# A change to a kernel

A Trainium2 kernel in Tile. Each change is traced through the code before it is run; then its result is given, and at the end why.

## The inputs

From the reference program:

~~~python
D_MODEL = 1024
BATCH = 1
SEQ = 1024
DEPTH = 1
DEC_BATCH = 8
DEC_SEQ = 4
PAST_LEN = 8192
PAGE_SIZE = 128
D_MIX = 2 * D_MODEL
POOL_WIDTH = D_MIX // 4
POOL_WINDOWS = (2, 4, 8, 16)
POOL_GROUPS = len(POOL_WINDOWS)
POOL_GDIM = POOL_WIDTH // POOL_GROUPS
POOL_BUF = max(POOL_WINDOWS) - 1
SSD_WIDTH = D_MIX // 2
SSD_HEAD_DIM = 64
SSD_HEADS = SSD_WIDTH // SSD_HEAD_DIM
SSD_GROUPS = 2
SSD_HPG = SSD_HEADS // SSD_GROUPS
SSD_STATE = 128
SSD_CHUNK = 128
SSD_GN = SSD_GROUPS * SSD_STATE
SSD_CONV_DIM = SSD_WIDTH + 2 * SSD_GN
CONV_WIDTH = 4
LRU_WIDTH = D_MIX // 4
LRU_HEADS = 8
LRU_HDIM = LRU_WIDTH // LRU_HEADS
LRU_C = 8.0
N_MEM = 256
MEM_HEADS = 4
MEM_HDIM = D_MODEL // MEM_HEADS
D_FF = -(-8 * D_MODEL // (3 * 256)) * 256
EPS = 1e-6
OFF_POOL = 0
OFF_Z = OFF_POOL + POOL_WIDTH
OFF_XBC = OFF_Z + SSD_WIDTH
OFF_DT = OFF_XBC + SSD_CONV_DIM
OFF_GATE = OFF_DT + SSD_HEADS
OFF_LRU = OFF_GATE + LRU_WIDTH
N_IN = OFF_LRU + LRU_WIDTH
F32 = jnp.float32
~~~

The reference program's inputs, by name, type and shape:

~~~text
x_prompt: float32 [1, 1024, 1024]
x_sample: float32 [8, 4, 1024]
mem_prompt: float32 [1, 256, 1024]
state_pool: float32 [1, 8, 15, 512]
state_ssd_conv: float32 [1, 8, 3, 1536]
state_ssd: float32 [1, 8, 16, 64, 128]
state_lru_conv: float32 [1, 8, 3, 512]
state_lru: float32 [1, 8, 512]
cache_mem_k: float32 [1, 8, 256, 4, 256]
cache_mem_v: float32 [1, 8, 256, 4, 256]
norm_mix: float32 [1, 1024]
w_in: float32 [1, 1024, 4112]
pool_w: float32 [1, 4, 128, 128]
pool_scale: float32 [1, 512]
ssd_conv_w: float32 [1, 4, 1536]
ssd_conv_b: float32 [1, 1536]
ssd_dt_bias: float32 [1, 16]
ssd_a_log: float32 [1, 16]
ssd_d: float32 [1, 16]
ssd_norm: float32 [1, 1024]
lru_conv_w: float32 [1, 4, 512]
lru_conv_b: float32 [1, 512]
lru_wa: float32 [1, 8, 64, 64]
lru_ba: float32 [1, 8, 64]
lru_wx: float32 [1, 8, 64, 64]
lru_bx: float32 [1, 8, 64]
lru_lambda: float32 [1, 512]
w_out: float32 [1, 2048, 1024]
norm_mem: float32 [1, 1024]
w_mem_q: float32 [1, 1024, 1024]
w_mem_k: float32 [1, 1024, 1024]
w_mem_v: float32 [1, 1024, 1024]
w_mem_o: float32 [1, 1024, 1024]
norm_ffn: float32 [1, 1024]
w_ffn_gate: float32 [1, 1024, 2816]
w_ffn_up: float32 [1, 1024, 2816]
w_ffn_down: float32 [1, 2816, 1024]
norm_final: float32 [1024]
~~~

## The kernel

This version passes the check below. Parts that the changes do not touch are left out, as marked.

~~~python
import heapq
import itertools
from contextlib import ExitStack
import concourse.bass as bass
import concourse.tile as tile
from concourse import mybir
from concourse._compat import with_exitstack
F32 = mybir.dt.float32
F32R = mybir.dt.float32r
AF = mybir.ActivationFunctionType
OP = mybir.AluOpType
PSUM = bass.MemoryType.PSUM
P = 128
SEQ, NB, NS = 1024, 8, 4
ST = NB * NS
T = SEQ + ST
CW = 352
NCH = 3
LASTP = SEQ - 2 * CW
DM = 1024
KD = DM // P
FF = 2816
FT = FF // P
FGROUPS = ((0, 6), (6, 6), (12, 6), (18, 4))
POOL_WINDOWS = (2, 4, 8, 16)
EPS = 1e-6
NCK = SEQ // P
CY = 15 + CW
def _offsets():
    widths = dict(conv=16 * 5, pscale=4, gmix=8, gmem=8, gffn=8, gfin=8, gssd=8, dskip=8, alog=16, dtb=16,
                  lba=4, lbx=4, lam=4, lh0=32, sconv=288, lconv=96, icnt=64)
    out, at = {}, 0
    for k, w in widths.items():
        out[k] = (at, at + w)
        at += w
    return out, at
COFF, NCONST = _offsets()
MOFF = dict(tri=(0, 128), ident=(128, 256), tris=(256, 352), blk=(352, 448), bsel=(448, 456))
NMASK = 456
# ... lines 40 to 43 left out
NSMALL = _at
@with_exitstack
def hybrid_step(ctx, tc, xT, memT, consts_d, masks_d, wbd_d, poolw_d, spool_d, w_kv, w_xbc, w_dt, w_lg, w_pool, w_z, h0_d,
                w_out1, w_out2, w_q, kc_d, vc_d, w_o, w_gu, w_down,
                yT, ktT, vN, smallo, pssd, sssd):
    nc = tc.nc
    ctx.enter_context(tc.manual_schedule(engines={mybir.EngineType.PE}))
    cp = ctx.enter_context(tc.tile_pool(name="cp", bufs=1))
    wp = ctx.enter_context(tc.tile_pool(name="wp", bufs=2))
    sl = ctx.enter_context(tc.tile_pool(name="sl", bufs=28))
    ps = ctx.enter_context(tc.tile_pool(name="ps", bufs=4, space=PSUM))
    dr = ctx.enter_context(tc.tile_pool(name="dr", bufs=1, space=bass.MemoryType.DRAM))
    cnt = [0]
    def nm(s):
        cnt[0] += 1
        return f"{s}{cnt[0]}"
    def slot(dt=F32, name="s"):
        return sl.tile([P, T], dt, tag="slot", name=nm(name))
    now, queue = [0], []
    def spawn(gen):
        step(gen)
    def step(gen):
        n = next(gen, None)
        if n is not None:
            heapq.heappush(queue, (now[0] + n, next(order), gen))
    def tick():
        now[0] += 1
        while queue and queue[0][0] <= now[0]:
            step(heapq.heappop(queue)[2])
    def drain():
        while queue:
            tick()
    order = itertools.count()
    def mmps():
        return ps.tile([P, CW], F32, tag="mm", name=nm("mm"), bufs=4)
    def smps(shape=(P, 512), name="sm"):
        return ps.tile(list(shape), F32, tag="sm", name=nm(name), bufs=4)
    def load_split(src, n):
        hi = wp.tile([P, n], F32R, tag="whi", name=nm("whi"), bufs=2, padded_shape=[P, 1024])
        lo = wp.tile([P, n], F32R, tag="wlo", name=nm("wlo"), bufs=2, padded_shape=[P, 1024])
        split_into(src, n, hi, lo)
        return hi, lo
    def split_into(src, n, hi, lo):
        for a in range(0, n, 512):
            b = min(a + 512, n)
            raw = wp.tile([P, b - a], F32, tag="wraw", name=nm("wraw"), bufs=3, padded_shape=[P, 512])
            nc.sync.dma_start(raw, src[:, a:b])
            nc.scalar.activation(hi[:, a:b], raw, AF.Copy)
            nc.vector.tensor_tensor(lo[:, a:b], raw, hi[:, a:b].bitcast(F32), op=OP.subtract)
    def load_split_whole(src):
        raw = slot(name="kvw")[:, :DM]
        nc.sync.dma_start(raw, src)
        hi = wp.tile([P, DM], F32R, tag="whi", name=nm("whi"), bufs=2)
        lo = wp.tile([P, DM], F32R, tag="wlo", name=nm("wlo"), bufs=2)
        nc.scalar.activation(hi, raw, AF.Copy)
        nc.vector.tensor_tensor(lo, raw, hi.bitcast(F32), op=OP.subtract)
        return hi, lo
    def strips():
        lists = [(w_xbc[m], DM) for m in (8, 10, 0, 1, 2, 3, 9, 11, 4, 5, 6, 7)]
        lists += [(w_pool[g], DM) for g in range(4)]
        lists += [(w_lg[4 * j + t], DM) for t in range(4) for j in range(2)]
        lists += [(w_z[m], DM) for m in range(8)]
        lists += [(w_out2[m], DM) for m in range(8)] + [(w_out1[m], DM) for m in range(8)]
        lists += [(w_q[m], DM) for m in range(8)]
        lists += [(w_o[g, m], 512) for g in range(2) for m in range(8)]
        for f0, nf in FGROUPS:
            lists += [(w_gu[j, f], DM) for f in range(f0, f0 + nf) for j in range(2)]
            if f0 + nf < FT:
                lists += [(w_down[m, :, f0 * P:(f0 + nf) * P], nf * P) for m in range(8)]
        ahead = None
        for s, n in lists:
            w, ahead = ahead, load_split(s, n)
            if w is not None:
                yield w
        yield ahead
    weights = strips()
    def unit(out, w, xs, cols, kk):
        whi, wlo = w
        for k in range(kk):
            a, b = k * P, k * P + P
            xh, xl = xs[k]
            nc.tensor.matmul(out, whi[:, a:b], xh[:, cols], start=k == 0, stop=False)
            nc.tensor.matmul(out, whi[:, a:b], xl[:, cols], start=False, stop=False)
            nc.tensor.matmul(out, wlo[:, a:b], xh[:, cols], start=False, stop=k == kk - 1)
            if k == kk // 2 - 1:
                tick()
        tick()
    def ch(c):
        return slice(c * CW, (c + 1) * CW)
    cst = cp.tile([P, NCONST], F32, name="cst")
    msk = cp.tile([P, NMASK], F32, name="msk")
    ones = cp.tile([P, P], F32, name="ones")
    nc.vector.memset(ones, 1.0)
    def cc(name, i=None, n=1):
        a, b = COFF[name]
        return cst[:, a:b] if i is None else cst[:, a + i:a + i + n]
    def mk(name):
        a, b = MOFF[name]
        return msk[:, a:b]
    ident = mk("ident")
    tri = mk("tri")
    tris = mk("tris")[:ST]
    sp = ctx.enter_context(tc.tile_pool(name="sp", bufs=2))
    ready = [True] * NCH
    def rstd(c, acc, rbc, n0=0, n1=2):
        ready[c] = False
        yield n0
        pv = smps(name="pv")
        w = (P, P, CW - 2 * P)
        for t in range(3):
            nc.tensor.matmul(pv[:w[t], t:t + 1], acc[:, t * P:t * P + w[t]], ones[:, :1], start=True, stop=True)
        v = sp.tile([P, 3], F32, tag="nv", name=nm("nv"))
        r = sp.tile([P, 3], F32, tag="nr", name=nm("nr"))
        q = sp.tile([P, 3], F32, tag="nq", name=nm("nq"))
        nc.gpsimd.memset(v, 1.0)
        nc.vector.tensor_scalar(v[:, :2], pv[:, :2], 1.0 / DM, EPS, op0=OP.mult, op1=OP.add)
        nc.vector.tensor_scalar(v[:w[2], 2:], pv[:w[2], 2:3], 1.0 / DM, EPS, op0=OP.mult, op1=OP.add)
        nc.scalar.activation(q, v, AF.Sqrt)
        nc.vector.reciprocal(r, q)
        nc.vector.tensor_tensor(q, r, r, op=OP.mult)
        nc.vector.tensor_tensor(q, q, v, op=OP.mult)
        nc.vector.tensor_scalar(q, q, -0.5, 1.5, op0=OP.mult, op1=OP.add)
        nc.vector.tensor_tensor(r, r, q, op=OP.mult)
        yield n1
        pb = smps(name="pb")
        for t in range(3):
            nc.tensor.transpose(pb[:, t * P:t * P + w[t]], r[:w[t], t:t + 1].to_broadcast([w[t], P]), ident[:w[t], :w[t]])
        nc.scalar.activation(rbc[:, ch(c)], pb[:, :CW], AF.Copy)
        ready[c] = True
    def scaled(c, fn):
        while not ready[c]:
            yield 1
        fn()
    def square_into(acc, src, first, tmp):
        if first:
            nc.scalar.activation(acc, src, AF.Square)
        else:
            nc.scalar.activation(tmp, src, AF.Square)
            nc.gpsimd.tensor_tensor(acc, acc, tmp, op=OP.add)
    def upair(hi, lo, src, gname, m, cols):
        nc.scalar.activation(hi[:, cols], src, AF.Copy, scale=cc(gname, m))
        nc.vector.scalar_tensor_tensor(lo[:, cols], src, cc(gname, m), hi[:, cols].bitcast(F32), op0=OP.mult, op1=OP.subtract)
    kv_dram = dr.tile([P, KD * 256], F32, name="kv_dram")
    v_dram = dr.tile([P, 2 * DM], F32, name="v_dram")
    ya_dram = dr.tile([P, 8, T], F32, name="ya_dram")
    h_dram = dr.tile([P, 8, T], F32, name="h_dram")
    mx_ = ExitStack()
    tp = mx_.enter_context(tc.tile_pool(name="tp", bufs=2))
    sd = mx_.enter_context(tc.tile_pool(name="sd", bufs=1))
    outs = sd.tile([P, NSMALL], F32, name="outs")
    def so(name):
        a, b = SOFF[name]
        return outs[:, a:b]
    nc.sync.dma_start(msk, masks_d)
    mhi = [slot(F32R, "mhi")[:, :DM].rearrange("p (k m) -> p k m", k=4) for _ in range(2)]
    mlo = [slot(F32R, "mlo")[:, :DM].rearrange("p (k m) -> p k m", k=4) for _ in range(2)]
    for j in range(2):
        mr = slot(name="mraw")[:, :DM].rearrange("p (k m) -> p k m", k=4)
        for k in range(4):
            nc.sync.dma_start(mr[:, k, :], memT[(4 * j + k) * P:(4 * j + k + 1) * P, :])
        nc.scalar.activation(mhi[j], mr, AF.Copy)
        nc.vector.tensor_tensor(mlo[j], mr, mhi[j].bitcast(F32), op=OP.subtract)
    mpairs = [(mhi[k // 4][:, k % 4, :], mlo[k // 4][:, k % 4, :]) for k in range(KD)]
    u = []
    rb0 = slot(name="rbc")
    acc = slot(name="acc")
    xs = []
    def load_x(k):
        x = slot(name="x")
        nc.sync.dma_start(x, xT[k * P:(k + 1) * P, :])
        if k == 0:
            nc.sync.dma_start(cst, consts_d)
        square_into(acc, x, k == 0, slot(name="sq") if k else None)
        xs.append(x)
    kvw = [load_split_whole(w_kv[0])]
    for m in range(8):
        kvw.append(load_split_whole(w_kv[m + 1]))
        load_x(m)
        pk = ps.tile([P, 256], F32, tag="mm", name=nm("pk"), bufs=4)
        unit(pk, kvw[m], mpairs, slice(0, 256), KD)
        kt = tp.tile([P, 256], F32, tag="cy", name=nm("kt"), bufs=5, padded_shape=[P, CY])
        nc.scalar.activation(kt, pk, AF.Copy)
        nc.scalar.dma_start(kv_dram[:, m * 256:(m + 1) * 256], kt)
        nc.scalar.dma_start(ktT[m * P:(m + 1) * P, :], kt)
    pv = [ps.tile([P, 512], F32, tag="mm", name=nm("pvv"), bufs=4) for _ in range(4)]
    for k in range(KD):
        if k < KD - 1:
            kvw.append(load_split_whole(w_kv[9 + k]))
        whi, wlo = kvw[8 + k]
        if k == 3:
            for c in range(NCH):
                spawn(rstd(c, acc[:, ch(c)], rb0, 1, 2))
        for i in range(2):
            for j in range(2):
                a, e = slice(i * P, (i + 1) * P), slice(j * 512, (j + 1) * 512)
                hi, lo = mpairs[k]
                nc.tensor.matmul(pv[2 * i + j], hi[:, a], whi[:, e], start=k == 0, stop=False)
                nc.tensor.matmul(pv[2 * i + j], lo[:, a], whi[:, e], start=False, stop=False)
                nc.tensor.matmul(pv[2 * i + j], hi[:, a], wlo[:, e], start=False, stop=k == KD - 1)
        tick()
    drain()
    for k in range(KD):
        hi, lo = slot(F32R, "uh"), slot(F32R, "ul")
        nc.vector.scalar_tensor_tensor(xs[k], xs[k], cc("gmix", k), rb0, op0=OP.mult, op1=OP.mult)
        nc.scalar.activation(hi, xs[k], AF.Copy)
        (nc.gpsimd if k % 2 else nc.vector).tensor_tensor(lo, xs[k], hi.bitcast(F32), op=OP.subtract)
        u.append((hi, lo))
    for i in range(2):
        for j in range(2):
            vn = sd.tile([P, 512], F32, tag="seg", name=nm("vn"), bufs=3)
            if j:
                nc.scalar.activation(vn, pv[2 * i + j], AF.Copy)
            else:
                nc.vector.tensor_copy(vn, pv[2 * i + j])
            nc.scalar.dma_start(v_dram[:, i * DM + j * 512:i * DM + j * 512 + 512], vn)
            nc.scalar.dma_start(vN[i * P:(i + 1) * P, j * 512:j * 512 + 512], vn)
    def softplus(p, x, n):
        tt = lambda tag: tp.tile([P, n], F32, tag=tag, name=nm("sp"), bufs=1, padded_shape=[P, CY])
# ... lines 262 to 275 left out
    wdt = tp.tile([P, KD * 16], F32, tag="cy", name="wdt", bufs=5, padded_shape=[P, CY])
    nc.sync.dma_start(wdt, w_dt)
    wdt3 = wdt.rearrange("p (k n) -> p k n", k=KD)
    dtT = slot(name="dtT")
    dpad = slot(F32R, name="dpad")[:, :DM]
    dpad3 = dpad.rearrange("p (k n) -> p k n", k=KD)
    nc.gpsimd.memset(dpad.bitcast(F32), 0.0)
    nc.scalar.activation(dpad3[:, :, :16], wdt3, AF.Copy)
    nc.vector.tensor_tensor(dpad3[:, :, 32:48], wdt3, dpad3[:, :, :16].bitcast(F32), op=OP.subtract)
    dA = sd.tile([P, 144], F32, name="dA")
    dAh = sd.tile([P, 128], F32R, name="dAh")
    dAl = sd.tile([P, 128], F32R, name="dAl")
    trir = sd.tile([P, P], F32R, name="trir")
    nc.gpsimd.tensor_copy(trir, tri)
    acs = sd.tile([P, 144], F32, name="acs")
    dst = sd.tile([P, 144], F32, name="dst")
    eacs = sd.tile([P, 144], F32, name="eacs")
    cd = sd.tile([P, 256], F32, name="cd")
    dt = sd.tile([P, 144], F32, name="dt")
    m4 = sd.tile([P, 4], F32, name="m4")
    hb = sd.tile([P, 8], F32, name="hb")
# ... lines 297 to 303 left out
    def time_steps():
        dts = tp.tile([48, 96], F32, tag="cy", name="dts", bufs=5, padded_shape=[P, CY])
# ... lines 306 to 311 left out
        dtx = tp.tile([P, 144], F32, tag="cy", name="dtx", bufs=5, padded_shape=[P, CY])
# ... lines 313 to 319 left out
        aneg = sd.tile([P, 16], F32, name="aneg")
# ... lines 321 to 326 left out
        dAb = tp.tile([ST, NB, 16], F32, tag="cy", name="dAb", bufs=5, padded_shape=[P, 23, 16])
# ... lines 328 to 330 left out
        spl = sd.tile([P, 4], F32, name="spl")
# ... lines 332 to 356 left out
    def conv_unit(c, psum, conv_i, sstate, pout, sout, prev, y):
        raw = tp.tile([P, 3 + CW], F32, tag="raw", name=nm("raw"), bufs=3)
# ... lines 359 to 368 left out
        if c == 2:
            rs = tp.tile([P, NB, 7], F32, tag="rs", name=nm("rs"), bufs=2)
# ... lines 371 to 378 left out
    def xbc_proj(tiles):
        for m in tiles:
# ... lines 381 to 383 left out
            for c in range(NCH):
                p = mmps()
                unit(p, w, u, ch(c), KD)
                y = tp.tile([P, CW], F32, tag="cy", name=nm("cy"), bufs=5, padded_shape=[P, CY])
# ... lines 388 to 393 left out
    def ssd_prompt(g):
        Bt, Ct = xbc[8 + g], xbc[10 + g]
        hs = sd.tile([P, 512], F32, tag=f"h{g}", name=nm("h"), bufs=1)
# ... lines 397 to 400 left out
        def first(c):
            segs = []
            for q in range(2):
# ... lines 404 to 410 left out
                seg = sd.tile([P, 4, P], F32, tag="seg", name=nm("seg"), bufs=3)
# ... lines 412 to 420 left out
            cbm = sd.tile([P, P], F32, tag="cbm", name=nm("cbm"), bufs=2)
            nc.vector.tensor_tensor(cbm, pcb[:, :P], tri, op=OP.mult)
            btok = sd.tile([P, P], F32, tag="btok", name=nm("btok"), bufs=2)
# ... lines 424 to 427 left out
            xdt = sd.tile([P, 512], F32, tag="xdt", name=nm("xdt"), bufs=2)
            nc.vector.tensor_tensor(r8(xdt), r8(px), bc8(dt, c), op=OP.mult)
            xdd = sd.tile([P, 512], F32, tag="xdd", name=nm("xdd"), bufs=1)
# ... lines 431 to 434 left out
        def second(c, segs, xdt, xdd, btok):
            yt = sd.tile([P, 512], F32, tag="yt", name=nm("yt"), bufs=1)
            if c:
                po = smps(name="po")
# ... lines 439 to 441 left out
            pst = smps(name="pst")
# ... lines 443 to 456 left out
        def third(c, yt):
            py = smps(name="py")
            for j in range(4):
                nc.tensor.transpose(py[:, j * P:(j + 1) * P], yt[:, j * P:(j + 1) * P], ident)
            for j in range(4):
                m = 4 * g + j
                nc.vector.scalar_tensor_tensor(xbc[m][:, tk(c)], xbc[m][:, tk(c)], cc("dskip", m), py[:, j * P:(j + 1) * P],
                                               op0=OP.mult, op1=OP.add)
# ... lines 465 to 476 left out
    def ssd_sample(g):
# ... lines 478 to 480 left out
        cs = sd.tile([P, ST], F32, tag="cs", name=nm("cs"), bufs=1)
        nc.gpsimd.tensor_copy(cs, Ct[:, tk])
        rep3 = lambda t: t[:, None, tk].to_broadcast([P, 3, ST])
        ex = sd.tile([ST, 8, 64], F32, tag="hx", name=nm("ex"), bufs=1, padded_shape=[P, 8, 64])
        nc.vector.tensor_copy(ex, eacs[:ST, hsl][:, :, None].to_broadcast([ST, 8, 64]))
        r3 = [tp.tile([P, 96], F32, tag="r3", name=nm("r3"), bufs=5) for _ in range(5)]
# ... lines 487 to 494 left out
        ebc = sd.tile([P, 4, ST], F32, tag="ebc", name=nm("ebc"), bufs=1)
# ... lines 496 to 498 left out
        cbm = sd.tile([ST, ST], F32, tag="cbms", name=nm("cbms"), bufs=1)
        nc.vector.tensor_tensor(cbm, pcb[:ST, :ST], tris[:, :ST], op=OP.mult)
        nc.tensor.transpose(pcb[:96, P:2 * P], r3[4], ident)
        b3 = sd.tile([96, P], F32R, tag="b3", name=nm("b3"), bufs=1)
# ... lines 503 to 508 left out
        xdt = sd.tile([96, 512], F32, tag=f"h{g}", name=nm("xdts"), bufs=1, padded_shape=[P, 512])
        nc.vector.tensor_tensor(r8(xdt), r8(px[:96]), bcs(dt), op=OP.mult)
        xdd = sd.tile([96, 512], F32, tag="hx", name=nm("xdds"), bufs=1, padded_shape=[P, 512])
        nc.gpsimd.tensor_tensor(r8(xdd), r8(xdt), bcs(dst), op=OP.mult)
        x3 = sd.tile([96, 512], F32R, tag="x3", name=nm("x3"), bufs=1)
# ... lines 514 to 520 left out
        seg = sd.tile([ST, 8, ST], F32, tag="segs", name=nm("segs"), bufs=1)
# ... lines 522 to 527 left out
        ysm = sd.tile([P, 4, ST], F32, tag="ysm", name=nm("ysm"), bufs=1)
# ... lines 529 to 533 left out
        yof = sd.tile([P, 4, ST], F32, tag="yof", name=nm("yof"), bufs=1)
        for b in range(NB):
            h0 = sd.tile([P, 512], F32, tag="hx" if b % 2 else f"h{g}", name=nm("h0"), bufs=1)
            nc.sync.dma_start(h0, h0_d[b, :, g * 512:(g + 1) * 512])
            bm = sd.tile([96, P], F32R, tag="bm", name=nm("bm"), bufs=2)
# ... lines 539 to 556 left out
    def ssd():
        yield from ssd_prompt(0)
        spawn(ssd_sample(0))
        yield from ssd_prompt(1)
        yield from ssd_sample(1)
    def lru_unit(t, c, p, raw, wbd, a, s, xgs):
        xc = tp.tile([P, CW], F32, tag="cy", name=nm("xc"), bufs=5, padded_shape=[P, CY])
# ... lines 564 to 566 left out
        pr = smps((P, CW), name="pr")
# ... lines 568 to 570 left out
        lt = lambda n: tp.tile([P, CW], F32, tag="l" + n, name=nm("l" + n), bufs=1, padded_shape=[P, CY])
        tr, ti, th = lt("r"), lt("i"), lt("h")
        ac, sc = a[:, ch(c)], s[:, ch(c)]
        nc.scalar.activation(tr, pr, AF.Tanh, scale=0.5, bias=hb[:, t:t + 1])
# ... lines 575 to 579 left out
        xg = tp.tile([P, CW], F32, tag="px", name=nm("xg"), bufs=3, padded_shape=[P, CY])
# ... lines 581 to 591 left out
        tv = tp.tile([P, NB], F32, tag="tv", name=nm("tv"), bufs=2)
# ... lines 593 to 598 left out
    def gate_unit(t, c, p, s):
        gt = tp.tile([P, CW], F32, tag="cy", name=nm("gt"), bufs=5, padded_shape=[P, CY])
        nc.scalar.activation(gt, p, AF.Gelu_apprx_tanh)
        yield 4
        nc.vector.tensor_tensor(gt, s[:, ch(c)], gt, op=OP.mult)
        nc.scalar.dma_start(ya_dram[:, 4 + t, ch(c)], gt)
    def lru():
        for t in range(4):
            wbd = sd.tile([P, 2, P], F32, tag="wbd", name=nm("wbd"), bufs=2)
# ... lines 608 to 620 left out
    H = 15
    def pool_unit(g, win, c, p, raws, pw):
        n = CW if c < 2 else LASTP
        raw = tp.tile([P, H + CW], F32, tag="px", name=nm("praw"), bufs=3)
# ... lines 625 to 630 left out
        if c == 2:
            rs = tp.tile([P, NB, H + NS], F32, tag="prs", name=nm("prs"), bufs=1)
# ... lines 633 to 636 left out
        pl = tp.tile([P, CW], F32, tag="cy", name=nm("pl"), bufs=5, padded_shape=[P, CY])
        s, L, d, i, lo = raw, H + n, 1, 0, 0
        while d < win:
            o = tp.tile([P, H + CW], F32, tag=("li", "lh")[i], name=nm("pws"), bufs=1)
# ... lines 641 to 644 left out
        if c == 0:
            e = tp.tile([P, 16], F32, tag="pe", name=nm("pe"), bufs=1)
            nc.vector.tensor_tensor(e, s[:, H:H + 16], cc("icnt", g * 16, 16), op=OP.mult)
            nc.vector.tensor_tensor(pl[:, :16], e, raw[:, H:H + 16], op=OP.subtract)
        if c == 2:
            s, d, i, lo = rs, 1, 0, 0
            while d < win:
                o = tp.tile([P, NB, H + NS], F32, tag=f"psb{i}", name=nm("psb"), bufs=1)
# ... lines 653 to 659 left out
        ya = tp.tile([P, CW], F32, tag="lr", name=nm("ya"), bufs=1, padded_shape=[P, CY])
        nc.scalar.activation(ya, pp, AF.Copy, scale=cc("pscale", g))
        nc.scalar.dma_start(ya_dram[:, g, ch(c)], ya)
    def pool():
        for g, win in enumerate(POOL_WINDOWS):
            pw = sd.tile([P, P], F32, tag="wbd", name=nm("pw"), bufs=2, padded_shape=[P, 2 * P])
            nc.sync.dma_start(pw, poolw_d[:, g])
            w = next(weights)
            raws = []
            for c in range(NCH):
                p = mmps()
                unit(p, w, u, ch(c), KD)
                spawn(pool_unit(g, win, c, p, raws, pw))
    z_pairs = []
    z_acc = []
    def z_proj(ms):
        for m in ms:
            if m == 0:
                z_acc.extend(sd.tile([P, CW], F32, tag="seg", name=nm("zacc"), bufs=3, padded_shape=[P, 512]) for _ in range(NCH))
# ... lines 679 to 681 left out
            for c in range(NCH):
                p = mmps()
                unit(p, w, u, ch(c), KD)
                zt = tp.tile([P, CW], F32, tag="cy", name=nm("zt"), bufs=5, padded_shape=[P, CY])
# ... lines 686 to 688 left out
                sq = tp.tile([P, CW], F32, tag="cy", name=nm("sq"), bufs=5, padded_shape=[P, CY]) if m else None
# ... lines 690 to 701 left out
    for m in range(3, 8):
        z_pairs.append((slot(F32R, "zh"), slot(F32R, "zl")))
    for c in range(NCH):
        for m in range(3, 8):
            upair(*z_pairs[m], xbc[m][:, ch(c)], "gssd", m, ch(c))
    mx_.close()
    rp = ctx.enter_context(tc.tile_pool(name="rp", bufs=1))
    rbc = rp.tile([P, T], F32, name="rbc")
    bp_ = ExitStack()
    bp = bp_.enter_context(tc.tile_pool(name="bp", bufs=1))
    h = [bp.tile([P, T], F32, tag="h", name=nm("h"), bufs=8) for _ in range(8)]
    for m in range(8):
        nc.sync.dma_start(h[m], xT[m * P:(m + 1) * P, :])
    for c in range(NCH):
        spawn(rstd(c, z_acc[c], rbc, 1, 2))
    ypairs = []
    def reload():
        for i in range(8):
            t = bp.tile([P, T], F32, tag="yr", name=nm("yr"), bufs=2)
            nc.sync.dma_start(t, ya_dram[:, i, :])
            hi, lo = slot(F32R, "yh"), slot(F32R, "yl")
            nc.scalar.activation(hi, t, AF.Copy)
            nc.vector.tensor_tensor(lo, t, hi.bitcast(F32), op=OP.subtract)
            ypairs.append((hi, lo))
            yield 5
    spawn(reload())
    for m in range(8):
        w = next(weights)
        for c in range(NCH):
            p = mmps()
            unit(p, w, z_pairs, ch(c), 8)
            def evac(m=m, c=c, p=p):
                t = bp.tile([P, CW], F32, tag="ev", name=nm("ev"), bufs=3)
                nc.vector.tensor_tensor(t, p, rbc[:, ch(c)], op=OP.mult)
                nc.gpsimd.tensor_tensor(h[m][:, ch(c)], h[m][:, ch(c)], t, op=OP.add)
            spawn(scaled(c, evac))
    drain()
    u = [(slot(F32R, "uh"), slot(F32R, "ul")) for _ in range(8)]
    def residual(m, c, p, acc, first, gname, tmp, last=True):
        hc = h[m][:, ch(c)]
        nc.vector.tensor_tensor(hc, hc, p, op=OP.add)
        if last:
            square_into(acc, hc, first, tmp)
            if gname:
                upair(*u[m], hc, gname, m, ch(c))
    acc = [rp.tile([P, CW], F32, tag=f"acc{c}", name=nm("acc"), bufs=1) for c in range(NCH)]
    for m in range(8):
        w = next(weights)
        for c in range(NCH):
            p = mmps()
            unit(p, w, ypairs, ch(c), 8)
            tmp = bp.tile([P, CW], F32, tag="ev", name=nm("ev"), bufs=3)
            residual(m, c, p, acc[c], m == 0, "gmem", tmp)
            if m == 7:
                spawn(rstd(c, acc[c], rbc, 2, 2))
        nc.scalar.dma_start(h_dram[:, m, :], h[m])
    bp_.close()
    s2 = ctx.enter_context(tc.tile_pool(name="s2", bufs=1))
    slot2 = lambda dt, name: s2.tile([P, T], dt, tag="slot2", name=nm(name), bufs=6)
    with ExitStack() as at:
        ap = at.enter_context(tc.tile_pool(name="ap", bufs=1))
        kts = [slot2(F32, "kt")[:, :DM].rearrange("p (k m) -> p k m", k=4) for _ in range(2)]
        vts = [slot2(F32, "vt")[:, :DM] for _ in range(2)]
        for i in range(2):
            nc.sync.dma_start(kts[i], kv_dram[:, i * DM:(i + 1) * DM].rearrange("p (k m) -> p k m", k=4))
            nc.sync.dma_start(vts[i], v_dram[:, i * DM:(i + 1) * DM])
        o = [None] * 8
        qq = [None] * 8
        def softmax(src, rows, out):
            mx = sp.tile([P, 1], F32, tag="mx", name=nm("mx"), bufs=4)
            sm = sp.tile([P, 1], F32, tag="smx", name=nm("smx"), bufs=4)
            nc.vector.tensor_reduce(mx[:rows], src, axis=mybir.AxisListType.X, op=OP.max)
            nc.vector.tensor_scalar(mx[:rows], mx[:rows], -1.0 / 16, None, op0=OP.mult)
            nc.scalar.activation(out, src, AF.Exp, scale=1.0 / 16, bias=mx[:rows], accum_out=sm[:rows])
            nc.vector.reciprocal(sm[:rows], sm[:rows])
            nc.vector.tensor_scalar(out, out, sm[:rows], None, op0=OP.mult)
        def q_proj(ms):
            for m in ms:
                qq[m] = slot(name="q")
                w = next(weights)
                for c in range(NCH):
                    p = mmps()
                    unit(p, w, u, ch(c), KD)
                    spawn(scaled(c, lambda m=m, c=c, p=p: nc.vector.tensor_tensor(qq[m][:, ch(c)], p, rbc[:, ch(c)], op=OP.mult)))
        def sample_head(hd):
            q = qq[2 * hd:2 * hd + 2]
            pst = smps(name="pst_")
            for bb in range(4):
                kb = ap.tile([P, 2, 2, 256], F32, tag="kvb", name=nm("kb"), bufs=4)
                nc.sync.dma_start(kb, kc_d[hd, bb])
                for j in range(2):
                    b = 2 * bb + j
                    for i in range(2):
                        for k in range(2):
                            nc.tensor.matmul(pst[:, i * ST + b * NS:i * ST + (b + 1) * NS], kb[:, j, k, i * P:(i + 1) * P],
                                             q[k][:, SEQ + b * NS:SEQ + (b + 1) * NS], start=k == 0, stop=k == 1)
            st = ap.tile([P, 2, ST], F32, tag="st", name=nm("st"), bufs=2)
            nc.vector.tensor_copy(st, pst[:, :2 * ST].rearrange("p (i r) -> p i r", i=2))
            yield 2
            pz = smps(name="pz")
            for i in range(2):
                nc.tensor.transpose(pz[:ST, i * P:(i + 1) * P], st[:, i, :], ident)
            pr = ap.tile([P, 256], F32, tag="prob", name=nm("probs"), bufs=4)
            softmax(pz[:ST, :256], ST, pr[:ST])
            yield 3
            pz2 = smps(name="pz2")
            for i in range(2):
                nc.tensor.transpose(pz2[:, i * ST:(i + 1) * ST], pr[:ST, i * P:(i + 1) * P], ident[:ST, :ST])
            st = ap.tile([P, 2, ST], F32, tag="st", name=nm("st"), bufs=2)
            nc.vector.tensor_copy(st, pz2[:, :2 * ST].rearrange("p (i r) -> p i r", i=2))
            yield 2
            po = smps(name="pos")
            for bb in range(4):
                vb = ap.tile([P, 2, 2, 256], F32, tag="kvb", name=nm("vb"), bufs=4)
                nc.sync.dma_start(vb, vc_d[hd, bb])
                for j in range(2):
                    b = 2 * bb + j
                    for jj in range(2):
                        for i in range(2):
                            nc.tensor.matmul(po[:, jj * ST + b * NS:jj * ST + (b + 1) * NS], vb[:, j, i, jj * P:(jj + 1) * P],
                                             st[:, i, b * NS:(b + 1) * NS], start=i == 0, stop=i == 1)
            for jj in range(2):
                nc.scalar.activation(o[2 * hd + jj][:, SEQ:], po[:, jj * ST:(jj + 1) * ST], AF.Copy)
        def head(hd):
            q = qq[2 * hd:2 * hd + 2]
            for m in (2 * hd, 2 * hd + 1):
                o[m] = slot(name="o")
            spawn(sample_head(hd))
            prs, ptts = {}, {}
            for lt in range(14):
                if lt < 8:
                    cols = slice(lt * P, (lt + 1) * P)
                    pss = smps((P, 256), name="pss")
                    for k in range(2):
                        m = 2 * hd + k
                        nc.tensor.matmul(pss, q[k][:, cols], kts[m // 4][:, m % 4, :], start=k == 0, stop=k == 1)
                    prs[lt] = ap.tile([P, 256], F32, tag="prob", name=nm("prob"), bufs=4)
                    softmax(pss, P, prs[lt])
                if 2 <= lt < 10:
                    i = lt - 2
                    if i % 4 == 0:
                        ptts[i // 4] = ap.tile([P, 2, 512], F32, tag="ptt", name=nm("ptt"), bufs=2)
                    ppt = smps((P, 256), name="ppt")
                    for j in range(2):
                        nc.tensor.transpose(ppt[:, j * P:(j + 1) * P], prs[i][:, j * P:(j + 1) * P], ident)
                    nc.scalar.activation(ptts[i // 4][:, :, i % 4 * P:(i % 4 + 1) * P], ppt.rearrange("p (i l) -> p i l", i=2), AF.Copy)
                if lt in (7, 8, 11, 12):
                    half, j = (0, lt - 7) if lt < 10 else (1, lt - 11)
                    poa = smps(name="poa")
                    for i in range(2):
                        a = hd * 256 + j * P
                        nc.tensor.matmul(poa, vts[i][:, a:a + P], ptts[half][:, i, :], start=i == 0, stop=i == 1)
                    nc.scalar.activation(o[2 * hd + j][:, half * 512:half * 512 + 512], poa, AF.Copy)
                yield 1
        def opairs(g):
            r = []
            for m in range(4 * g, 4 * g + 4):
                hi, lo = slot(F32R, "oh"), slot(F32R, "ol")
                for c in range(NCH):
                    nc.scalar.activation(hi[:, ch(c)], o[m][:, ch(c)], AF.Copy)
                    nc.vector.tensor_tensor(lo[:, ch(c)], o[m][:, ch(c)], hi[:, ch(c)].bitcast(F32), op=OP.subtract)
                r.append((hi, lo))
            return r
        q_proj((0, 1))
        for hd in range(3):
            spawn(head(hd))
            q_proj((2 * hd + 2, 2 * hd + 3))
        op0 = opairs(0)
        h = [slot2(F32, "h") if m < 2 else slot(name="h") for m in range(8)]
        for m in range(8):
            nc.sync.dma_start(h[m], h_dram[:, m, :])
        spawn(head(3))
        def w_o_half(g, op):
            for m in range(8):
                w = next(weights)
                for c in range(NCH):
                    p = mmps()
                    unit(p, w, op, ch(c), 4)
                    if g:
                        tmp = ap.tile([P, CW], F32, tag="ev", name=nm("ev"), bufs=2)
                        residual(m, c, p, acc[c], m == 0, "gffn", tmp)
                        if m == 7:
                            spawn(rstd(c, acc[c], rbc, 2, 2))
                    else:
                        residual(m, c, p, None, False, None, None, last=False)
        w_o_half(0, op0)
        drain()
        op1 = opairs(1)
        acc = [rp.tile([P, CW], F32, tag=f"acc{c}", name=nm("acc"), bufs=1) for c in range(NCH)]
        u = [(slot(F32R, "uh"), slot2(F32R, "ul") if m < 4 else slot(F32R, "ul")) for m in range(8)]
        w_o_half(1, op1)
    with tc.tile_pool(name="fp", bufs=1) as fp:
        def hidden(f0, nf):
            hid = []
            for f in range(f0, f0 + nf):
                wg = next(weights)
                wu = next(weights)
                hh = slot(F32R, "hh")
                hl = slot(F32R, "hl") if f - f0 < 4 else fp.tile([P, T], F32R, tag="hl", name=nm("hl"), bufs=2)
                for c in range(NCH):
                    pg, pu = mmps(), mmps()
                    unit(pg, wg, u, ch(c), KD)
                    unit(pu, wu, u, ch(c), KD)
                    def evac(c=c, pg=pg, pu=pu, hh=hh, hl=hl):
                        t1 = fp.tile([P, CW], F32, tag="t1", name=nm("t1"), bufs=2)
                        t2 = fp.tile([P, CW], F32, tag="t2", name=nm("t2"), bufs=2)
                        nc.vector.tensor_tensor(t1, pg, rbc[:, ch(c)], op=OP.mult)
                        nc.scalar.activation(t1, t1, AF.Silu)
                        nc.vector.tensor_tensor(t2, pu, rbc[:, ch(c)], op=OP.mult)
                        nc.vector.tensor_tensor(t2, t2, t1, op=OP.mult)
                        nc.scalar.activation(hh[:, ch(c)], t2, AF.Copy)
                        nc.vector.tensor_tensor(hl[:, ch(c)], t2, hh[:, ch(c)].bitcast(F32), op=OP.subtract)
                    spawn(scaled(c, evac))
                hid.append((hh, hl))
            return hid
        for f0, nf in FGROUPS[:-1]:
            hid = hidden(f0, nf)
            for m in range(8):
                w = next(weights)
                for c in range(NCH):
                    p = mmps()
                    unit(p, w, hid, ch(c), nf)
                    nc.vector.tensor_tensor(h[m][:, ch(c)], h[m][:, ch(c)], p, op=OP.add)
        f0, nf = FGROUPS[-1]
        hid = hidden(f0, nf)
        ws = []
        for m in range(8):
            t = slot(F32R, "wd")
            split_into(w_down[m, :, f0 * P:(f0 + nf) * P], nf * P, t[:, :nf * P], t[:, nf * P:2 * nf * P])
            ws.append((t[:, :nf * P], t[:, nf * P:2 * nf * P]))
        acc = [rp.tile([P, CW], F32, tag=f"acc{c}", name=nm("acc"), bufs=1) for c in range(NCH)]
        def finish(c):
            yield from rstd(c, acc[c], rbc, 2, 2)
            for m in range(8):
                hc = h[m][:, ch(c)]
                nc.vector.scalar_tensor_tensor(hc, hc, cc("gfin", m), rbc[:, ch(c)], op0=OP.mult, op1=OP.mult)
                nc.sync.dma_start(yT[m * P:(m + 1) * P, ch(c)], hc)
        for c in range(NCH):
            for m in range(8):
                p = mmps()
                unit(p, ws[m], hid, ch(c), nf)
                tmp = fp.tile([P, CW], F32, tag="ev", name=nm("ev"), bufs=2)
                residual(m, c, p, acc[c], m == 0, None, tmp)
            spawn(finish(c))
        drain()
_OUTS = dict(yT=(DM, T), ktT=(DM, 256), vN=(256, DM), smallo=(P, NSMALL), pssd=(P, DM), sssd=(NB, P, DM))
def _layout(i):
    import numpy as np
    c = np.ascontiguousarray
    def strips(w, kk=None):
        k, m = w.shape
        return c(w.reshape(k // P, P, m // P, P).transpose(2, 1, 0, 3).reshape(m // P, P, k))
    def feat(v):
        f = v.shape[-1]
        v = v.reshape(-1, f // P, P)
        return c(v.transpose(2, 1, 0)).reshape(P, -1)
    def rows(v):
        return np.broadcast_to(v.reshape(1, -1), (P, v.size))
    w_in = i["w_in"][0]
    off = np.cumsum([0, 512, 1024, 1536, 16, 512, 512])
    part = [w_in[:, a:b] for a, b in zip(off[:-1], off[1:])]
    a = {}
    a["xT"] = c(np.concatenate([i["x_prompt"][0].T, i["x_sample"].reshape(ST, DM).T], axis=1))
    a["memT"] = c(i["mem_prompt"][0].T)
    conv = np.concatenate([np.concatenate([i["ssd_conv_w"][0], i["ssd_conv_b"]]), np.concatenate([i["lru_conv_w"][0], i["lru_conv_b"]])], axis=1)
# ... lines 967 to 979 left out
    m[:ST, 256:352] = np.tile((ss <= ls) & (ss // NS == ls // NS), 3)
    m[:ST, 352:448] = np.tile(ss // NS == ls // NS, 3)
# ... lines 982 to 985 left out
        for hd in range(8):
# ... lines 987 to 991 left out
    a["w_kv"] = np.concatenate([strips(i["w_mem_k"][0]), i["w_mem_v"][0].reshape(KD, P, DM)])
# ... lines 993 to 1015 left out
    def back(name, *lead):
        a, b = SOFF[name]
        n = int(np.prod(lead))
        return c(s[:, a:b].reshape(P, -1, n).transpose(2, 1, 0).reshape(1, *lead, -1))
# ... lines 1020 to 1025 left out
def kernel(**inputs):
    import numpy as np
    import concourse.bacc as bacc
    from concourse.bass_utils import run_bass_kernel_spmd
    arrays = _layout({k: np.asarray(v) for k, v in inputs.items()})
    nc = bacc.Bacc("TRN2", target_bir_lowering=False, num_devices=1)
    args = {k: nc.dram_tensor(k, a.shape, mybir.dt.from_np(a.dtype), kind="ExternalInput").ap() for k, a in arrays.items()}
    args |= {k: nc.dram_tensor(k, s, F32, kind="ExternalOutput").ap() for k, s in _OUTS.items()}
    with tile.TileContext(nc) as tc:
        hybrid_step(tc, **args)
    r = run_bass_kernel_spmd(nc, [arrays], core_ids=[0])
    return _unlayout(r.results[0])
~~~

## The check

Each version is built for the chip and then run in the instruction-level simulator with its race detector on. The run must end, and the outputs must be finite and agree with the reference within bounds. A version can fail by a data race, a semaphore race, a deadlock, NaN or inf, wrong values, a read of memory that it has not written, or a refusal by the build. The simulator fills memory that was never written with NaN and refuses most reads of bytes that still belong to an earlier tile. Tile gives a tile its slot at its first write; tiles of one tag take their slots in the order in which the code first writes them, while other ready work may be reordered; a deadlock over slots is found when the kernel is built.

## Change 1, to the kernel above

~~~diff
--- before.py
+++ after.py
@@ -90,14 +90,6 @@
             nc.sync.dma_start(raw, src[:, a:b])
             nc.scalar.activation(hi[:, a:b], raw, AF.Copy)
             nc.vector.tensor_tensor(lo[:, a:b], raw, hi[:, a:b].bitcast(F32), op=OP.subtract)
-    def load_split_whole(src):
-        raw = slot(name="kvw")[:, :DM]
-        nc.sync.dma_start(raw, src)
-        hi = wp.tile([P, DM], F32R, tag="whi", name=nm("whi"), bufs=2)
-        lo = wp.tile([P, DM], F32R, tag="wlo", name=nm("wlo"), bufs=2)
-        nc.scalar.activation(hi, raw, AF.Copy)
-        nc.vector.tensor_tensor(lo, raw, hi.bitcast(F32), op=OP.subtract)
-        return hi, lo
     def strips():
         lists = [(w_xbc[m], DM) for m in (8, 10, 0, 1, 2, 3, 9, 11, 4, 5, 6, 7)]
         lists += [(w_pool[g], DM) for g in range(4)]
@@ -194,15 +186,25 @@
     def so(name):
         a, b = SOFF[name]
         return outs[:, a:b]
-    nc.sync.dma_start(msk, masks_d)
     mhi = [slot(F32R, "mhi")[:, :DM].rearrange("p (k m) -> p k m", k=4) for _ in range(2)]
     mlo = [slot(F32R, "mlo")[:, :DM].rearrange("p (k m) -> p k m", k=4) for _ in range(2)]
+    mr = [slot(name="mraw")[:, :DM].rearrange("p (k m) -> p k m", k=4) for _ in range(2)]
+    raws = [slot(name="kvw")[:, :DM] for _ in range(4)]
+    def kv_strip(i):
+        hi, lo = slot(F32R, "kvh")[:, :DM], slot(F32R, "kvl")[:, :DM]
+        nc.sync.dma_start(raws[i % 4], w_kv[i])
+        nc.scalar.activation(hi, raws[i % 4], AF.Copy)
+        nc.vector.tensor_tensor(lo, raws[i % 4], hi.bitcast(F32), op=OP.subtract)
+        return hi, lo
+    kvw = []
+    mem3 = memT.rearrange("(k p) m -> p k m", p=P)
     for j in range(2):
-        mr = slot(name="mraw")[:, :DM].rearrange("p (k m) -> p k m", k=4)
-        for k in range(4):
-            nc.sync.dma_start(mr[:, k, :], memT[(4 * j + k) * P:(4 * j + k + 1) * P, :])
-        nc.scalar.activation(mhi[j], mr, AF.Copy)
-        nc.vector.tensor_tensor(mlo[j], mr, mhi[j].bitcast(F32), op=OP.subtract)
+        nc.sync.dma_start(mr[j], mem3[:, 4 * j:4 * j + 4, :])
+        for k in range(0, 4, 2):
+            nc.scalar.activation(mhi[j][:, k:k + 2], mr[j][:, k:k + 2], AF.Copy)
+            nc.vector.tensor_tensor(mlo[j][:, k:k + 2], mr[j][:, k:k + 2], mhi[j][:, k:k + 2].bitcast(F32), op=OP.subtract)
+        if j == 0:
+            kvw.append(kv_strip(0))
     mpairs = [(mhi[k // 4][:, k % 4, :], mlo[k // 4][:, k % 4, :]) for k in range(KD)]
     u = []
     rb0 = slot(name="rbc")
@@ -211,14 +213,15 @@
     def load_x(k):
         x = slot(name="x")
         nc.sync.dma_start(x, xT[k * P:(k + 1) * P, :])
-        if k == 0:
-            nc.sync.dma_start(cst, consts_d)
         square_into(acc, x, k == 0, slot(name="sq") if k else None)
         xs.append(x)
-    kvw = [load_split_whole(w_kv[0])]
+    kvw.append(kv_strip(1))
     for m in range(8):
-        kvw.append(load_split_whole(w_kv[m + 1]))
         load_x(m)
+        kvw.append(kv_strip(m + 2))
+        if m == 3:
+            nc.sync.dma_start(cst, consts_d)
+            nc.sync.dma_start(msk, masks_d)
         pk = ps.tile([P, 256], F32, tag="mm", name=nm("pk"), bufs=4)
         unit(pk, kvw[m], mpairs, slice(0, 256), KD)
         kt = tp.tile([P, 256], F32, tag="cy", name=nm("kt"), bufs=5, padded_shape=[P, CY])
@@ -227,8 +230,8 @@
         nc.scalar.dma_start(ktT[m * P:(m + 1) * P, :], kt)
     pv = [ps.tile([P, 512], F32, tag="mm", name=nm("pvv"), bufs=4) for _ in range(4)]
     for k in range(KD):
-        if k < KD - 1:
-            kvw.append(load_split_whole(w_kv[9 + k]))
+        if k < KD - 2:
+            kvw.append(kv_strip(10 + k))
         whi, wlo = kvw[8 + k]
         if k == 3:
             for c in range(NCH):
@@ -757,7 +760,7 @@
         nc.scalar.dma_start(h_dram[:, m, :], h[m])
     bp_.close()
     s2 = ctx.enter_context(tc.tile_pool(name="s2", bufs=1))
-    slot2 = lambda dt, name: s2.tile([P, T], dt, tag="slot2", name=nm(name), bufs=6)
+    slot2 = lambda dt, name: s2.tile([P, T], dt, tag="slot2", name=nm(name), bufs=5)
     with ExitStack() as at:
         ap = at.enter_context(tc.tile_pool(name="ap", bufs=1))
         kts = [slot2(F32, "kt")[:, :DM].rearrange("p (k m) -> p k m", k=4) for _ in range(2)]
@@ -783,50 +786,52 @@
                     p = mmps()
                     unit(p, w, u, ch(c), KD)
                     spawn(scaled(c, lambda m=m, c=c, p=p: nc.vector.tensor_tensor(qq[m][:, ch(c)], p, rbc[:, ch(c)], op=OP.mult)))
-        def sample_head(hd):
-            q = qq[2 * hd:2 * hd + 2]
-            pst = smps(name="pst_")
+        blk8 = ap.tile([P, NB, ST], F32, name="blk8")
+        nc.gpsimd.memset(blk8, 0.0)
+        for b in range(NB):
+            nc.gpsimd.memset(blk8[:, b, b * NS:(b + 1) * NS], 1.0)
+        def load_cache(src, hd):
+            t = [ap.tile([P, 2, 2, 256], F32, tag="kvb", name=nm("kvb"), bufs=4) for _ in range(4)]
             for bb in range(4):
-                kb = ap.tile([P, 2, 2, 256], F32, tag="kvb", name=nm("kb"), bufs=4)
-                nc.sync.dma_start(kb, kc_d[hd, bb])
-                for j in range(2):
-                    b = 2 * bb + j
-                    for i in range(2):
-                        for k in range(2):
-                            nc.tensor.matmul(pst[:, i * ST + b * NS:i * ST + (b + 1) * NS], kb[:, j, k, i * P:(i + 1) * P],
-                                             q[k][:, SEQ + b * NS:SEQ + (b + 1) * NS], start=k == 0, stop=k == 1)
-            st = ap.tile([P, 2, ST], F32, tag="st", name=nm("st"), bufs=2)
-            nc.vector.tensor_copy(st, pst[:, :2 * ST].rearrange("p (i r) -> p i r", i=2))
+                nc.sync.dma_start(t[bb], src[hd, bb])
+            return t
+        def sample_head(hd, kb):
+            qz = ap.tile([P, 2, NB, ST], F32, tag="qz", name=nm("qz"), bufs=1)
+            for k in range(2):
+                nc.gpsimd.tensor_tensor(qz[:, k], qq[2 * hd + k][:, None, SEQ:].to_broadcast([P, NB, ST]), blk8, op=OP.mult)
             yield 2
-            pz = smps(name="pz")
+            pss = smps((ST, 256), name="psa")
+            for b in range(NB):
+                for k in range(2):
+                    nc.tensor.matmul(pss, qz[:, k, b, :], kb[b // 2][:, b % 2, k, :], start=b + k == 0, stop=b + k == NB)
+            vb = load_cache(vc_d, hd)
+            pr = ap.tile([P, 256], F32, tag="prob", name=nm("probs"), bufs=4)
+            softmax(pss, ST, pr[:ST])
+            yield 3
+            ppt = smps(name="ppa")
             for i in range(2):
-                nc.tensor.transpose(pz[:ST, i * P:(i + 1) * P], st[:, i, :], ident)
-            pr = ap.tile([P, 256], F32, tag="prob", name=nm("probs"), bufs=4)
-            softmax(pz[:ST, :256], ST, pr[:ST])
+                nc.tensor.transpose(ppt[:, i * ST:(i + 1) * ST], pr[:ST, i * P:(i + 1) * P], ident[:ST, :ST])
+            pz = ap.tile([P, 2, NB, ST], F32, tag="qz", name=nm("pz"), bufs=1)
+            for i in range(2):
+                nc.vector.tensor_tensor(pz[:, i], ppt[:, None, i * ST:(i + 1) * ST].to_broadcast([P, NB, ST]), blk8, op=OP.mult)
             yield 3
-            pz2 = smps(name="pz2")
-            for i in range(2):
-                nc.tensor.transpose(pz2[:, i * ST:(i + 1) * ST], pr[:ST, i * P:(i + 1) * P], ident[:ST, :ST])
-            st = ap.tile([P, 2, ST], F32, tag="st", name=nm("st"), bufs=2)
-            nc.vector.tensor_copy(st, pz2[:, :2 * ST].rearrange("p (i r) -> p i r", i=2))
+            po = smps((ST, 256), name="poz")
+            for b in range(NB):
+                for i in range(2):
+                    nc.tensor.matmul(po, pz[:, i, b, :], vb[b // 2][:, b % 2, i, :], start=b + i == 0, stop=b + i == NB)
+            os_ = ap.tile([ST, 256], F32, tag="os", name=nm("os"), bufs=1)
+            nc.scalar.activation(os_, po, AF.Copy)
             yield 2
-            po = smps(name="pos")
-            for bb in range(4):
-                vb = ap.tile([P, 2, 2, 256], F32, tag="kvb", name=nm("vb"), bufs=4)
-                nc.sync.dma_start(vb, vc_d[hd, bb])
-                for j in range(2):
-                    b = 2 * bb + j
-                    for jj in range(2):
-                        for i in range(2):
-                            nc.tensor.matmul(po[:, jj * ST + b * NS:jj * ST + (b + 1) * NS], vb[:, j, i, jj * P:(jj + 1) * P],
-                                             st[:, i, b * NS:(b + 1) * NS], start=i == 0, stop=i == 1)
-            for jj in range(2):
-                nc.scalar.activation(o[2 * hd + jj][:, SEQ:], po[:, jj * ST:(jj + 1) * ST], AF.Copy)
+            pot = smps(name="pot")
+            for j in range(2):
+                nc.tensor.transpose(pot[:, j * ST:(j + 1) * ST], os_[:, j * P:(j + 1) * P], ident[:ST, :ST])
+            for j in range(2):
+                nc.scalar.activation(o[2 * hd + j][:, SEQ:], pot[:, j * ST:(j + 1) * ST], AF.Copy)
         def head(hd):
             q = qq[2 * hd:2 * hd + 2]
             for m in (2 * hd, 2 * hd + 1):
                 o[m] = slot(name="o")
-            spawn(sample_head(hd))
+            spawn(sample_head(hd, kbs[hd]))
             prs, ptts = {}, {}
             for lt in range(14):
                 if lt < 8:
@@ -862,14 +867,18 @@
                     nc.vector.tensor_tensor(lo[:, ch(c)], o[m][:, ch(c)], hi[:, ch(c)].bitcast(F32), op=OP.subtract)
                 r.append((hi, lo))
             return r
+        kbs = [load_cache(kc_d, 0)]
         q_proj((0, 1))
         for hd in range(3):
+            if hd:
+                kbs.append(load_cache(kc_d, hd))
             spawn(head(hd))
             q_proj((2 * hd + 2, 2 * hd + 3))
         op0 = opairs(0)
-        h = [slot2(F32, "h") if m < 2 else slot(name="h") for m in range(8)]
+        h = [slot2(F32, "h") if m < 1 else slot(name="h") for m in range(8)]
         for m in range(8):
             nc.sync.dma_start(h[m], h_dram[:, m, :])
+        kbs.append(load_cache(kc_d, 3))
         spawn(head(3))
         def w_o_half(g, op):
             for m in range(8):
@@ -881,7 +890,7 @@
                         tmp = ap.tile([P, CW], F32, tag="ev", name=nm("ev"), bufs=2)
                         residual(m, c, p, acc[c], m == 0, "gffn", tmp)
                         if m == 7:
-                            spawn(rstd(c, acc[c], rbc, 2, 2))
+                            spawn(rstd(c, acc[c], rbc, 4, 2))
                     else:
                         residual(m, c, p, None, False, None, None, last=False)
         w_o_half(0, op0)
@@ -897,7 +906,7 @@
                 wg = next(weights)
                 wu = next(weights)
                 hh = slot(F32R, "hh")
-                hl = slot(F32R, "hl") if f - f0 < 4 else fp.tile([P, T], F32R, tag="hl", name=nm("hl"), bufs=2)
+                hl = slot(F32R, "hl") if f - f0 < 3 else fp.tile([P, T], F32R, tag="hl", name=nm("hl"), bufs=3)
                 for c in range(NCH):
                     pg, pu = mmps(), mmps()
                     unit(pg, wg, u, ch(c), KD)
~~~

### Trace

1. The hunks in order.
 - `load_split_whole` goes (tags `whi`/`wlo`). `kv_strip` replaces it with three users of tag `slot`: four persistent `raws`, plus `kvh` and `kvl` per strip.
 - `mr` becomes two tiles, each loaded by one DMA through `mem3`, with the splits done in pairs of k.
 - `cst` and `msk` load at `m == 3`.
 - The strip lookahead becomes two.
 - `slot2` goes from 6 to 5 buffers.
 - `sample_head` is rewritten with `blk8`, `qz`, `os` and `load_cache` (tag `kvb`).
 - `h` keeps one tile in `slot2`.
 - The last attention `rstd` delay goes from 2 to 4.
 - `hl` takes 3 tiles from `slot` and 3 from `fp`.

2. Are the strip indices right? `kv_strip(0)` is appended at `j == 0` and `kv_strip(1)` before the loop. m=0..7 appends 2..9, and k=0..5 appends 10..15 under `k < KD - 2`. The readers are `kvw[m]` (0..7) and `kvw[8 + k]` (8..15). All 16 exist before use: unit 0 has strips 0 to 2, and k=7 reads strip 15, appended at k=5. `w_kv` is 8 strips concatenated with 8 V blocks, each [128,1024].

3. Can rewriting `raws[i % 4]` lose data? Strip 4 reuses the tile of strip 0, whose readers are the `activation` and the `tensor_tensor`. Both accesses name the same tile, so Tile records the write-after-read and orders the DMA behind them.

4. Does tag `slot` (28) jam in this phase? Held tiles are mhi/mlo 4, raws 4, acc 1, xs up to 8 and rb0 1, making 18. Ten remain for strip pairs and one `sq`. Unit m needs pair m, and in code order at most three pairs are ahead of PE, so 18+6+1=25. Early on the two `mr` tiles add 2, while xs is still small. A later pair waits only on earlier instructions, and PE follows code order. Next come 16 `uh`/`ul` with 8 xs and rb0: 25, once strips and raws are read. No cycle appears.

5. Who reads `cst` or `msk` before m=3? `square_into` uses neither, and the K units use neither. The first `ident` read is in `rstd`, spawned at k=3 of the V loop; `cc("gmix")` follows `drain()`. Both DMAs are written earlier in the code, so the reads depend on them.

6. Shape of `mem3`: `(k p) m -> p k m` on a DRAM tensor gives [128,8,256]. The slice 4j:4j+4 matches `mr[j]` [128,4,256], and k=0 and k=2 cover all four blocks. The partition steps lie on dim 0 on the SBUF side, so that hazard is absent.

7. Is the sample score algebra right? `blk8[:, b, 4b:4b+4]` is 1 and the rest 0, the zeroing memset coming first. `qz[:, k, b, :]` is [128,32] with only batch b's four columns kept. For b=0 the matmul fills rows 0..3 and writes zeros elsewhere; b=3 adds to rows 12..15; b=7 to rows 28..31. The right side is `kb[b // 2][:, b % 2, k, :]` [128,256], the same batch and feature chunk the removed code used as stationary operand. The output is [32,256].

8. Could the start and stop flags misfire? `b + k == 0` holds only for (0,0). `b + k == NB` means 8, and with k≤1 and b≤7 that is only (7,1). By the Trainium skill's PSUM page, the first matmul clears the bits of its bank and quadrant, and later ones add where bits are set. All 16 matmuls write the same 32 rows and 256 columns, consecutively within one step, so no other group opens inside that bank.

9. The value side: `ppt` holds two transposes [128,32]. `pz` multiplies each by `blk8`, and `vb[b // 2][:, b % 2, i, :]` supplies memory chunk i by 256 features. `po` is [32,256]; two transposes of `os_` give [128,32] into `o[2 * hd + j][:, SEQ:]`, and T−SEQ is 32. Softmax gets `pss` with rows 32, and `pr[:ST]` matches.

10. Operand legality: GpSimd touches only `blk8`, `qz` and `qq`, all SBUF. The skill forbids it PSUM; the `pz` product reads `ppt` on VectorE, with its one PSUM input. Every PSUM write is 4-byte.

11. Does `kvb` (4 buffers) deadlock? `kb` fills all four. `vb` is first written after the 16 score matmuls have been issued, so it waits on them and they wait on nothing later. Head 1's `kb` needs head 0's `vb` free: `po` is issued at tick 2+3+3=8 after the spawn, and `q_proj` between heads gives 2×3×2=12 ticks. Head 3's load likewise follows head 2's `po`. `qz` with one buffer serves qz, pz, then the next qz, each after the earlier matmuls in code order.

12. Are `qq` columns written before `qz` reads them? The closest case is head 0. `rstd` of chunk 2 finishes 4 ticks after its spawn, and `q_proj((0, 1))` spans 12, so chunk 2's evacuations are traced before `spawn(head(0))`.

13. `prob` with 4 buffers: the sample tile lives from tick 2 to tick 5. At tick 5 the holders are the sample, prs[3], prs[4] and prs[5]: four. `sm` tiles are each read out in the step that fills them, so no bank is held across a yield.

14. `slot2` at 5: 2 kt, 2 vt and h[0] are 5. Later the four `ul` replace kt and vt, whose last reads precede `drain()`. In `slot`, before the second output projection: h 7, op1 8, u 12, total 27. In the feed-forward: h 7, u 12, hh 6, hl 3, total exactly 28, with op1 already read by PE. The fp `hl` needs 3 for f−f0=3,4,5 and has 3. In the last group the 8 `wd` tiles may wait for u, which the preceding hidden units release.

15. Space: `ap` grows by 1024+2048+1024−512=3584 bytes per partition against 4224 saved in `slot2`. `fp` grows by 4224 against the same 4224. Neither phase grows.

16. The `rstd` delay 4: with c=0 spawned at t, the chunks finish at t+6, t+8 and t+10. The hidden evacuations come at t+8, t+12 and t+16, so none wait. `nv`/`nr` with 2 buffers hold at most two chunks: at t+8 chunk 0 is done.

17. No fault stands. The riskiest new access is the exact-fit `slot` use in the feed-forward, closed by `f - f0 < 3` with `bufs=3` in `fp`. Next is the shared accumulation in `pss` and `po`, closed by `start=b + k == 0` and its counterpart `start=b + i == 0`. The left-out lines touch neither. The forecast is a pass.

Verdict before the run: it passes the check (chance of passing: 88 in 100).

### Result

The version passed the check.

## Why change 1 passed

A near version deadlocked:

~~~text
DeadlockException: Deadlock detected!
Tile nv2567_17404 (needed by I-17407, InstMemset from kernel.py::150) is waiting for a slot of tag 'nv' of pool 'sp' (bufs=2); all of that tag's slots are held by nv2526_17073, nv2547_17245.
[cut]
~~~

From that version to this one:

~~~diff
--- before.py
+++ after.py
@@ -907,5 +907,5 @@
                 wu = next(weights)
                 hh = slot(F32R, "hh")
-                hl = slot(F32R, "hl") if f - f0 < 4 else fp.tile([P, T], F32R, tag="hl", name=nm("hl"), bufs=2)
+                hl = slot(F32R, "hl") if f - f0 < 3 else fp.tile([P, T], F32R, tag="hl", name=nm("hl"), bufs=3)
                 for c in range(NCH):
                     pg, pu = mmps(), mmps()
~~~

The easiest break is tag `slot` with `bufs=28`. The change drops `slot2` to five tiles and writes `slot2(F32, "h") if m < 1 else slot(name="h")`, so seven `h` tiles sit in `slot`, one more than before. With them stand twelve `u` tiles (eight `uh`, four `ul`). A six-wide group adds six `hh`.

`hl = slot(F32R, "hl") if f - f0 < 3` adds three: 7+12+6+3=28. The near version's `< 4` gives 29. The last `hh` of the first group then finds 28 held: `h` is needed to the end, `u` by the remaining hidden units, and each `hh` or `hl` by down units that also need the missing tile. PE keeps code order, so nothing frees. The earlier kernel was safe with `< 4` because `h[1]` sat in `slot2`: 6+12+6+4=28.

The message names `nv`, likely a symptom. The gaps of 21 and 20 between its three names match `finish`. `memset(v, 1.0)` needs no data, so two tiles could take slots early; their later readers are stuck behind the jam, and the third waits. Only the `hl` line differs, and it does not touch `nv`. The rule, a tile waits for a free slot of its tag, comes from the message; the count from the code.

The trace in hindsight. Step 14 decided it: 7+12+6+3 is exactly 28, closed by `f - f0 < 3`; step 17 named it the riskiest access. Step 16's `nv` count concerns the `rstd` after attention; the near version's message fits the one in `finish`, where `nv` is only where the jam shows. The pass settles for the simulator the open points on `kvb`, `qz` and the accumulation in `pss` and `po`. Behaviour on a chip: not run.

To carry over. When a change moves a long-lived tile into a shared tag, recount that tag at its fullest later phase, here `h`, `u`, `hh` and `hl` against 28. A deadlock message may name a different tag that is only waiting behind the full one.
